# A change to a kernel

A Trainium2 kernel in raw Bass. Each change is traced through the code before it is run; then its result is given, and at the end why.

## The inputs

From the reference program:

~~~python
D_MODEL = 1024
BATCH = 1
SEQ = 256
DEPTH = 2
CTX_LEN = 256
GRID_W = 64
N_HEADS = 8
QK_NOPE = 64
QK_ROPE = 32
QK_DIM = QK_NOPE + QK_ROPE
V_DIM = 64
Q_LORA = 384
KV_LORA = 256
ROPE_BASE = 10000.0
Q_BLOCK = 128
ATTN_W = N_HEADS * V_DIM
ATTN_SCALE = QK_DIM ** -0.5
POOL_WINDOWS = (2, 4, 8, 16)
POOL_GROUPS = 4
POOL_GC = 128
POOL_W = POOL_GROUPS * POOL_GC
FFT_GROUPS = 4
FFT_GC = 128
FFT_W = FFT_GROUPS * FFT_GC
N_BRANCH = 3
OFF_Q = 0
OFF_KV = OFF_Q + Q_LORA
OFF_KR = OFF_KV + KV_LORA
OFF_POOL = OFF_KR + QK_ROPE
OFF_FFT = OFF_POOL + POOL_W
OFF_GATE = OFF_FFT + FFT_W
IN_COLS = OFF_GATE + N_BRANCH * D_MODEL
D_FF = 2816
N_EXPERTS = 8
TOP_K = 2
D_FF_EXPERT = 2816
N_DENSE = (DEPTH + 1) // 2
N_MOE = DEPTH // 2
EPS = 1e-6
kernel_name = "hybrid_mla_pool_fourier_moe_dit"
_drawn_inputs = setup_inputs
def setup_inputs(seed: int = 0) -> dict:
    key = jax.random.key(seed)
    ks = iter(jax.random.split(key, 40))
    D = D_MODEL
    def nrm(shape, scale):
        return jax.random.normal(next(ks), shape, jnp.float32) * scale
    def gain(shape):
        return 1.0 + nrm(shape, 0.02)
    return {
        'x': nrm((BATCH, SEQ, D), 1.0),
        'c': nrm((BATCH, D), 1.0),
        'ctx': nrm((BATCH, CTX_LEN, D), 1.0),
        'c_ctx': nrm((D,), 1.0),
        'w_mod': nrm((DEPTH, D, 6 * D), 0.5 * D ** -0.5),
        'b_mod': nrm((DEPTH, 6 * D), 0.02),
        'g_norm1': gain((DEPTH, D)),
        'w_in': nrm((DEPTH, D, IN_COLS), D ** -0.5),
        'b_gate': nrm((DEPTH, N_BRANCH * D), 0.02),
        'g_q': gain((DEPTH, Q_LORA)),
        'w_uq': nrm((DEPTH, Q_LORA, N_HEADS, QK_DIM), Q_LORA ** -0.5),
        'g_kv': gain((DEPTH, KV_LORA)),
        'w_ukv': nrm((DEPTH, KV_LORA, N_HEADS, QK_NOPE + V_DIM), KV_LORA ** -0.5),
        'w_pool': nrm((DEPTH, POOL_GROUPS, POOL_GC, POOL_GC), POOL_GC ** -0.5),
        's_pool': 1.0 + nrm((DEPTH, POOL_W), 0.1),
        'w_oa': nrm((DEPTH, ATTN_W, D), ATTN_W ** -0.5),
        'w_ob': nrm((DEPTH, POOL_W, D), POOL_W ** -0.5),
        'w_oc': nrm((DEPTH, FFT_W, D), FFT_W ** -0.5),
        'w_out': nrm((DEPTH, D, D), D ** -0.5),
        'g_norm2': gain((DEPTH, D)),
        'ffn_w1': nrm((N_DENSE, D, D_FF), D ** -0.5),
        'ffn_w3': nrm((N_DENSE, D, D_FF), D ** -0.5),
        'ffn_w2': nrm((N_DENSE, D_FF, D), D_FF ** -0.5),
        'moe_router': nrm((N_MOE, D, N_EXPERTS), D ** -0.5),
        'moe_bias': nrm((N_MOE, N_EXPERTS), 0.01),
        'moe_w1': nrm((N_MOE, N_EXPERTS, D, D_FF_EXPERT), D ** -0.5),
        'moe_w3': nrm((N_MOE, N_EXPERTS, D, D_FF_EXPERT), D ** -0.5),
        'moe_w2': nrm((N_MOE, N_EXPERTS, D_FF_EXPERT, D), D_FF_EXPERT ** -0.5),
        'g_final': gain((D,)),
    }
def setup_inputs(seed=0):
    import zlib
    import numpy as np
    out = dict(_drawn_inputs(seed))
    spreads = {}
    factors = {'ctx': 3.38,
     'g_norm1': 5.706,
     'b_gate': 8.0,
     'g_q': 8.0,
     'g_kv': 8.0,
     'g_norm2': 3.626,
     'moe_bias': 3.604,
     'g_final': 2.732}
    for name, (base, spread) in spreads.items():
        noise = np.random.default_rng([zlib.crc32(name.encode()), seed]).standard_normal(out[name].shape)
        drawn = base * np.exp(spread * noise) if base else spread * noise
        out[name] = __import__('jax').numpy.asarray(drawn.astype(out[name].dtype))
    for name, factor in factors.items():
        out[name] = (out[name] * factor).astype(out[name].dtype)
    return out
~~~

## The kernel

This version passes the check below. Parts that the changes do not touch are left out, as marked.

~~~python
import concourse.bass as bass
from concourse import mybir
from concourse.alu_op_type import AluOpType as ALU
ACT = mybir.ActivationFunctionType
F32 = mybir.dt.float32
F32R = mybir.dt.float32r
I32 = mybir.dt.int32
U32 = mybir.dt.uint32
AX = mybir.AxisListType.X
P = 128
D = 1024
KD = D // P
SEQ = 256
# ... lines 14 to 23 left out
KKV = KV_LORA // P
SCALE = float(QK) ** -0.5
GROUPS = 4
PAD = 8
# ... lines 28 to 33 left out
EXPERTS = 8
# ... lines 35 to 39 left out
SPLIT = 3
DIRECT = 3
DENSE_STAGE = 3
DENSE_SPLIT = 2
# ... lines 44 to 52 left out
CHUNKS = FF // CW
# ... lines 54 to 56 left out
SLOTS = 128
LINE = 512
MOE_UNITS = EXPERTS * UNITS
assert UNITS % STAGE == 0 and UNITS % SPLIT == 0 and EXPERTS % PAIR == 0
SCATTER_AT = (1, 2)
GATHER_AT = (4, 6)
def split_stream():
    tiles = []
    for layer in range(DEPTH):
# ... lines 66 to 68 left out
        if layer == 0:
            for half, ks in enumerate(DOWN):
# ... lines 71 to 74 left out
class Walk:
    def __init__(self):
        self.first, self.step, at, ends = {}, {}, 0, set()
        for key, n in split_stream():
            pair = [p for p in TOGETHER if key in p]
            step = 2 if pair else 1
            start = at - n + 1 if pair and key == pair[0][1] else at
            self.first[key], self.step[key] = start, step
            at += n
            last = start + step * (n - 1)
            ends.add(last)
# ... lines 86 to 91 left out
        self.number = {b: n + 1 for n, b in enumerate(self.marks)}
    def block(self, key, k):
        return self.first[key] + self.step[key] * k
# ... lines 95 to 100 left out
EARLY_MODS = KD
# ... lines 102 to 110 left out
def mod_plan():
    plan = {("start", 0): START_UNITS // 2, ("start", 1): START_UNITS // 2}
    plan |= {("in", 0, j): n for j, n in enumerate((1, 1, 1, 1, 1, 1, 0, 0, 0, 0, 1, 0, 1, 0))}
# ... lines 114 to 141 left out
    "gate": KD * BRANCHES, "o_full": KD * BRANCHES, "o_used": KD * BRANCHES, "y_add": 2 * KD,
    "y_hi": KD, "y_lo": KD, "x_mix": KD,
}
_CHUNKS = EXPERTS * CHUNKS
# ... lines 146 to 152 stand in the diff
def expert_steps(x):
    for c in range(CHUNKS):
        cc = x * CHUNKS + c
        for n, kind in enumerate(STEPS):
            if cc == 0 and kind == "w":
                continue
            yield (3 * cc - 1 + n if cc else n), cc, c, kind
def load_order(walk, direct_at):
    out, seen = [], set()
    def add(item):
        if item not in seen:
            seen.add(item)
            out.append(item)
    def tile(*key):
        for u in range(walk.first[key] // SPLIT_BLOCKS, walk.first[key + ("end",)] // SPLIT_BLOCKS + 1):
            add(("s", u))
    for layer in range(DEPTH):
# ... lines 170 to 173 left out
        for key in [("pool", layer), ("v", layer), ("head", layer, 0)]:
            add(("d", direct_at[key]))
        for m in range(KD * BRANCHES):
            tile("gate", layer, m)
            if m % 4 == 2 and m < 2 * (HEADS - 1):
                add(("d", direct_at[("head", layer, m // 4 + 1)]))
            add(("d", direct_at[("proj", layer, m // 2)]))
        for j in range(KD):
            tile("out", layer, j)
        if layer == 0:
            for half, ks in enumerate(DOWN):
# ... lines 185 to 191 left out
def build(nc, A):
    walk = Walk()
    direct = direct_stream()
    direct_at = {key: n for n, key in enumerate(direct)}
# ... lines 196 to 215 left out
    ones = fixed.take("ones", [P, P])
    ident = fixed.take("ident", [P, P])
    iota = fixed.take("iota", [P, P])
    before = fixed.take("before", [P, P])
# ... lines 220 to 231 left out
    router = fixed.take("router", [P, KD, EXPERTS])
    r_bias = fixed.take("r_bias", [P, EXPERTS])
# ... lines 234 to 323 left out
    htok = Region(max(ex.at, nr.at))
    htok_hi = htok.take("htok_hi", [P, 2, D], F32R)
    htok_lo = htok.take("htok_lo", [P, 2, D], F32R)
    rt_logit = htok.take("rt_logit", [P, 2, EXPERTS])
    rt_top = htok.take("rt_top", [P, 2, 8])
    rt_index = htok.take("rt_index", [P, 2, 8], U32)
    rt_indexf = htok.take("rt_indexf", [P, 2, 8])
    rt_one = htok.take("rt_one", [P, 2, 2, EXPERTS])
    rt_w = htok.take("rt_w", [P, 2, 5])
    comb = htok.take("comb", [P, 2, 2 * EXPERTS])
    mask = htok.take("mask", [P, 2, EXPERTS])
    posm = htok.take("posm", [P, 2, 2, 2 * EXPERTS])
    most = htok.take("most", [P, 1])
    most_i = htok.take("most_i", [P, 1], I32)
    sel = htok.take("sel", [P, 2, SLOTS], F32R)
    selT = htok.take("selT", [P, 2, SEQ], F32R)
    xg_hi = htok.take("xg_hi", [P, 2, KD, SLOTS], F32R)
    xg_lo = htok.take("xg_lo", [P, 2, KD, SLOTS], F32R)
    w_slot = htok.take("w_slot", [P, 2])
    xrow = htok.take("xrow", [P, D])
# ... lines 344 to 352 left out
    ps = [nc.alloc_psum_tensor(f"ps{b}", [P, 512], F32) for b in range(8)]
    def hslot(k, n):
        slots = KD * SEQ // n
        return hf[:, :, :].rearrange("p k t -> p (k t)")[:, (k % slots) * n:(k % slots) * n + n]
    sems = {}
    def S(name):
        if name not in sems:
            sems[name] = nc.alloc_semaphore(name)
        return sems[name]
# ... lines 362 to 393 left out
    def passed(name, p):
        return FIRST_PASS[name] * p
# ... lines 396 to 399 left out
    def nth(tag):
        return [t for t, _ in norms].index(tag)
# ... lines 402 to 413 left out
    def _(sp):
# ... lines 415 to 472 left out
        sp.wait_ge(S("most_ready"), 1)
# ... lines 474 to 481 left out
    def _(act):
# ... lines 483 to 508 left out
        def root(tag, first):
            n = T - first
            act.wait_ge(S("norm_var"), nth(tag) + 1)
            act.activation(std[:, 0:n // P], var[:, 0:n // P], ACT.Sqrt).then_inc(S("norm_std"), 1)
        def norm(tag, first):
# ... lines 514 to 526 left out
            def hi(k):
                act.wait_ge(S("norm_hf"), 2 * KD * nth(tag) + len(parts) * (k + 1))
                act.activation(h_hi[:, k, first:T], hslot(k, n), ACT.Copy).then_inc(S("norm_hhi"), 1)
            act.wait_ge(S("norm_coef"), 2 * nth(tag) + 2)
            for k in range(KD):
                act.wait_ge(S("norm_nt"), KD * nth(tag) + k + 1)
                if k >= slots:
                    act.wait_ge(S("norm_hlo"), KD * nth(tag) + k - slots + 1)
# ... lines 535 to 547 left out
        for layer in range(DEPTH):
            lc = c0(layer)
            if layer == 0:
# ... lines 551 to 553 left out
                for g in range(EARLY_GROUPS):
                    act.wait_ge(S("mod_rows"), g + 1)
                    act.activation(m_rows[:, g * GC:(g + 1) * GC], ps[2 + g][0:2, :], ACT.Copy).then_inc(S("m_rows"), 1)
# ... lines 557 to 559 left out
            for j, name in enumerate(TILES):
# ... lines 561 to 565 left out
                src = ps[j % 2][:, 0:T - a]
                if name.startswith("kv"):
                    dst = pkv[:, int(name[2]), a:T]
                elif name.startswith("q"):
                    dst = pq[:, int(name[1]), a:T]
                elif name.startswith("fft"):
                    dst = pf[:, int(name[3]), a:T]
                else:
                    if name == "pool0":
                        act.wait_ge(S("pads"), earlier("pads", layer) + 1)
                    dst = pool_in[:, int(name[4]), a // SEQ:2, PAD:PAD + SEQ]
                    src = src.rearrange("p (s t) -> p s t", t=SEQ)
                act.activation(dst, src, ACT.Copy).then_inc(S("in_evac"), 1)
                if name == "q2":
                    for i in range(KKV + KQ):
# ... lines 581 to 585 left out
                        rows = pkv[:, i, :] if i < KKV else pq[:, i - KKV, s0:T]
                        act.activation(lsq[:, i % 2, s0:T], rows, ACT.Square).then_inc(S("lsq"), 1)
# ... lines 588 to 592 left out
            for n in range(GROUPS * len(streams(layer))):
# ... lines 594 to 596 left out
                act.activation(fg[:, n % 2, :], ps[2 + n % 2][:, :], ACT.Copy).then_inc(S("fg"), 1)
# ... lines 598 to 601 left out
            def query_rows(h):
                act.wait_ge(S("qk_full"), qk_full(layer, "q", h))
                at = head_at(h)[0]
                act.activation(qT[at:at + NOPE, h % 2, lc:T], ps[7][at:at + NOPE, 0:T - lc], ACT.Copy).then_inc(S("qk_rows"), 1)
            def key_rows(h):
# ... lines 607 to 610 left out
                act.activation(kT[at:at + NOPE, h % 2, :], ps[7][at:at + NOPE, :], ACT.Copy).then_inc(S("qk_rows"), 1)
            for t in range(T // P):
# ... lines 613 to 615 left out
                act.activation(v_rows(t), ps[2 + t % 2][:, :], ACT.Copy).then_inc(S("v_sb"), 1)
            todo = items(layer)
            per = len(todo) // HEADS
            def exps(n):
# ... lines 620 to 623 left out
                act.activation(prob[:, n % 2, 0:keys], ps[2 + n % 2][:, 0:keys], ACT.Exp, scale=SCALE,
                               bias=stat[:, 1, n % 4:n % 4 + 1], accum_out=stat[:, 2, n % 4:n % 4 + 1])\
                    .then_inc(S("prob"), 1)
            def probs_t(n):
# ... lines 628 to 631 left out
                act.activation(pT[:, n % 2, 0:keys], ps[4 + n % 2][:, 0:keys], ACT.Copy).then_inc(S("pT"), 1)
# ... lines 633 to 660 left out
            def merged_hi(j):
                act.wait_ge(S("y_add"), earlier("y_add", layer) + KD + j + 1)
                act.activation(ym_hi[:, j, lc:T], yacc[:, j, lc:T], ACT.Copy, scale=0.5).then_inc(S("y_hi"), 1)
# ... lines 664 to 674 left out
            if layer == 0:
                def hidden_hi(i):
# ... lines 677 to 679 left out
                    act.activation(u_hi[:, i % USLOTS, :], fu[:, i % 2, :], ACT.Copy).then_inc(S("u_hi"), 1)
                for half, ks in enumerate(DOWN):
                    for i in ks:
                        split_hi(walk.units_up_to("upu", i) + 1)
                        act.wait_ge(S("walked"), walk.tile("upg", i))
                        if i == 0:
                            act.wait_ge(S("norm_hlo"), KD * nth("n2_0") + KD)
# ... lines 687 to 691 left out
                    for j in range(KD):
                        split_hi(walk.units_up_to("down", half, j) + 1)
                        if half == 1:
                            square("n1_1", 0, j)
# ... lines 696 to 705 stand in the diff
                act.wait_ge(S(f"e_in{w % STAGE}"), passed("e_in", p) + v0 * 16 + 16 * (w // STAGE + 1))
                act.wait_ge(used, passed("e_used", p) + v0 * STAGE + (w + 1))
                act.activation(ehi[:, w % SPLIT, :], estage[:, w % STAGE, :], ACT.Copy).then_inc(S("e_hi_done"), 1)
            def gathered_rows(e, x):
# ... lines 710 to 715 stand in the diff
                    act.activation(xg_hi[:, x % 2, 4 * f:4 * f + 4, :], ps[5 + f][:, :].rearrange("p (k s) -> p k s", s=SLOTS), ACT.Copy)\
                        .then_inc(S("xg_hi"), 1)
            def turned_select(e, x):
                act.wait_ge(S("st_full"), passed("st_full", p) + e + (x + 1))
                act.activation(selT[:, x % 2, :], ps[7][:, 0:SEQ], ACT.Copy).then_inc(S("selT"), 1)
                act.activation(w_slot[:, x % 2:x % 2 + 1], ps[7][:, SEQ:SEQ + 1], ACT.Copy).then_inc(S("w_slot"), 1)
            def hidden_hi(c_, pc):
                act.wait_ge(S("tr_full"), passed("tr_full", p) + c_ + (pc + 1))
                act.activation(ehT_hi[:, pc % 2, :, :], ps[2][:, pc % 2 * 256:pc % 2 * 256 + 256].rearrange("p (b s) -> p b s", s=SLOTS), ACT.Copy)\
                    .then_inc(S("ehT_hi"), 1)
            def rows_hi(e, x, v0, w):
                act.wait_ge(used, passed("e_used", p) + v0 * STAGE + (SPLIT + w + 1))
# ... lines 728 to 731 left out
                for f in range(2):
                    act.activation(y_rows[:, 2 * f:2 * f + 2, 0:SEQ], ps[3 + f][:, :].rearrange("p (a c) -> p a c", a=2), ACT.Copy,
                                   scale=w_slot[:, (x - 1) % 2:(x - 1) % 2 + 1]).then_inc(S("y_hi_e"), 1)
            def expert(e, v0, c_, x):
                for w, cc, c, kind in expert_steps(x):
                    if kind == "ga":
                        if x + 1 < EXPERTS and c == GATHER_AT[0] + 1:
                            gathered_rows(e, x + 1)
                        if x + 1 < EXPERTS and c == GATHER_AT[1] + 1:
                            gathered_hi(e, x + 1)
                            turned_select(e, x + 1)
# ... lines 743 to 748 stand in the diff
                        rows_hi(e, x, v0, w)
# ... lines 750 to 761 stand in the diff
            expert(0, 0, 0, 0)
            with act.Fori(0, EXPERTS // PAIR - 1) as e2:
                for x in (1, 2):
                    expert(e2 * PAIR, e2 * (PAIR * UNITS // STAGE), e2 * (PAIR * CHUNKS), x)
            expert(0, 0, 0, EXPERTS - 1)
            act.activation(warm[:, p:p + 1], ones[:, 0:1], ACT.Sqrt)
# ... lines 768 to 770 left out
            act.wait_ge(used, passed("e_used", p) + SPLIT + MOE_UNITS)
        def last_rows_hi(tag):
            slot = w_slot[:, (EXPERTS - 1) % 2:(EXPERTS - 1) % 2 + 1]
            for f in range(2):
                act.activation(y_rows[:, 2 * f:2 * f + 2, 0:SEQ], ps[3 + f][:, :].rearrange("p (a c) -> p a c", a=2), ACT.Copy, scale=slot)\
# ... lines 776 to 778 left out
        with act.If(most_r[0] > SLOTS):
# ... lines 780 to 786 left out
    def _(dve):
        split_at = [0]
        def split_lo(upto):
            while split_at[0] < min(upto, walk.units):
                u = split_at[0]
                dve.wait_ge(S("hi_done"), u + 1)
                dve.tensor_tensor(wlo[:, u % DENSE_SPLIT, :, :], stage[:, u % DENSE_STAGE, :].rearrange("p (b c) -> p b c", c=P),
                                  whi[:, u % DENSE_SPLIT, :, :], ALU.subtract).then_inc(S("lo_done"), 1)
                split_at[0] += 1
        def inverse_root(tag, first):
            n = T - first
            dve.wait_ge(S("norm_ss"), summed(tag))
            dve.tensor_scalar(var[:, 0:n // P], bank(tag)[:, 0:n // P], 1.0 / D, EPS, ALU.mult, ALU.add).then_inc(S("norm_var"), 1)
            dve.wait_ge(S("norm_std"), 1 * nth(tag) + 1)
            dve.reciprocal(rstd[:, 0:n // P], std[:, 0:n // P]).then_inc(S("norm_rstd"), 1)
            dve.wait_ge(S("norm_rstd"), 1 * nth(tag) + 1)
            for t in range(n // P):
                ins = dve.tensor_scalar(diag[:, t, :], ident[:, :], rstd[:, t:t + 1], None, ALU.mult)
            ins.then_inc(S("norm_diag"), 1)
        def add_square(tag, first, k):
            n = T - first
            dve.wait_ge(S("norm_sq"), KD * nth(tag) + k + 1)
# ... lines 809 to 811 left out
            dve.tensor_tensor(sq[:, 0, 0:n], sq[:, 0, 0:n], sq[:, square_slot(tag, k), 0:n], ALU.add).then_inc(S("norm_add"), 1)
        def norm(tag, first):
# ... lines 814 to 816 left out
            dve.wait_ge(S("norm_all"), nth(tag) + 1)
            if tag == "fin":
                for g in range(2):
                    dve.tensor_tensor(nt[:, g, :].rearrange("p (a t) -> p a t", a=2), xT[:, 4 * g:4 * g + 2, SEQ:T],
                                      bank(tag)[:, 0:SEQ].unsqueeze(1).to_broadcast([P, 2, SEQ]), ALU.mult).then_inc(S("fin_nt"), 1)
# ... lines 822 to 825 left out
            def lo(k):
                dve.wait_ge(S("norm_hhi"), KD * nth(tag) + k + 1)
                dve.tensor_tensor(h_lo[:, k, first:T], hslot(k, n), h_hi[:, k, first:T], ALU.subtract)\
                    .then_inc(S("norm_hlo"), 1)
            parts = 2 if first == 0 else 1
            for k in range(KD):
                if k >= 2:
                    dve.wait_ge(S("norm_hf"), 2 * KD * nth(tag) + parts * (k - 1))
                dve.tensor_tensor(nt[:, k % 2, 0:n], xT[:, k, first:T], ps[6][:, 0:n], ALU.mult).then_inc(S("norm_nt"), 1)
                if k >= 2:
                    lo(k - 2)
            lo(KD - 2)
            lo(KD - 1)
        def coefs(layer, i):
            for s in (0, 1):
# ... lines 841 to 844 left out
                dve.scalar_tensor_tensor(coef[:, 2 * layer + i, s, :], mod[:, layer, s, at:at + KD], 1.0,
                                         gains[:, 2 * layer + i, :], ALU.add, ALU.mult)\
                    .then_inc(S("norm_coef"), 1)
        def turned_mods():
            rows = ps[7][:, 0:2 * EARLY_MODS].rearrange("p (j s) -> p j s", s=2)
            for s in (0, 1):
                dve.tensor_tensor(mod[:, 0, s, 0:EARLY_MODS], rows[:, :, s], b_mod[:, 0, 0:EARLY_MODS], ALU.add).then_inc(S("mods"), 1)
        def mods(layer, first, last):
            dve.wait_ge(S("mod_unit"), unit[0])
            for s in (0, 1):
                upto = min(last, 2 * KD) if layer == 1 and s == 0 else last
                dve.tensor_tensor(mod[:, layer, s, first:upto], mod[:, layer, s, first:upto], b_mod[:, layer, first:upto],
                                  ALU.add).then_inc(S("mods"), 1)
        unit = [0]
        def cond_rows(times):
            dve.wait_ge(S("crow_t"), times)
            dve.scalar_tensor_tensor(crow[:, :, :], crow[:, :, :], 1.0, gw[:, :, :], ALU.add, ALU.mult).then_inc(S("crow"), 1)
            dve.wait_ge(S("crow"), times)
        def mod_units(*key):
            for _ in range(mod_plan().get(key, 0)):
                u = unit[0]
                if u < START_UNITS:
                    if u % (START_UNITS // 2) == 0:
                        dve.wait_ge(S(f"start_in{u // (START_UNITS // 2)}"), 16 * START_UNITS // 2)
                    rows = mw_b[:, u, :]
                else:
                    at = u - START_UNITS
                    dve.wait_ge(S(f"mod_in{at % 2}"), 16 * (at // 2 + 1))
                    rows = gw[:, at % 2, :]
# ... lines 874 to 876 left out
                for s in mod_streams(layer, j):
                    dst = rows if s == 1 else junk[key[0]][:, :]
                    ins = dve.scalar_tensor_tensor(dst, rows, 0.5, crow[:, s, :], ALU.mult, ALU.mult,
# ... lines 880 to 900 left out
        for layer in range(DEPTH):
            lc = c0(layer)
            norm(f"n1_{layer}", 0)
            for j, name in enumerate(TILES):
# ... lines 905 to 921 left out
                if name == "fft2":
# ... lines 923 to 927 left out
                    for i in range(KKV + KQ):
                        s0 = 0 if i < KKV else lc
                        rows = pkv[:, i, :] if i < KKV else pq[:, i - KKV, s0:T]
# ... lines 931 to 960 left out
            def row_max(n):
                _, _, keys = todo[n]
                dve.wait_ge(S("s_full"), earlier("s_full", layer) + n + 1)
                dve.tensor_reduce(stat[:, 0, n % 4:n % 4 + 1], ps[2 + n % 2][:, 0:keys], AX, ALU.max).then_inc(S("max"), 1)
# ... lines 965 to 1022 left out
            def merged_lo(j):
                dve.wait_ge(S("y_hi"), earlier("y_hi", layer) + j + 1)
                dve.scalar_tensor_tensor(ym_lo[:, j, lc:T], yacc[:, j, lc:T], 0.5, ym_hi[:, j, lc:T], ALU.mult, ALU.subtract)\
# ... lines 1026 to 1032 left out
            for j in range(KD):
# ... lines 1034 to 1037 left out
                for s in streams(layer):
                    at = s * SEQ
                    ins = dve.scalar_tensor_tensor(xT[:, j, at:at + SEQ], ps[4 + j % 2][:, at - lc:at - lc + SEQ],
                                                   mod[:, layer, s, 2 * KD + j:2 * KD + j + 1],
                                                   xT[:, j, at:at + SEQ], ALU.mult, ALU.add)
# ... lines 1043 to 1052 left out
            if layer == 0:
                for half, ks in enumerate(DOWN):
                    for i in ks:
# ... lines 1056 to 1063 left out
                        dve.tensor_tensor(u_lo[:, i % USLOTS, :], fu[:, i % 2, :], u_hi[:, i % USLOTS, :], ALU.subtract)\
# ... lines 1065 to 1068 left out
                    for j in range(KD):
# ... lines 1070 to 1075 left out
                        for s in (0, 1):
                            at = s * SEQ
                            ins = dve.scalar_tensor_tensor(xT[:, j, at:at + SEQ], ps[4 + j % 2][:, at:at + SEQ],
                                                           mod[:, 0, s, 5 * KD + j:5 * KD + j + 1],
                                                           xT[:, j, at:at + SEQ], ALU.mult, ALU.add)
# ... lines 1081 to 1085 left out
                coefs(1, 1)
        chain = [0]
        def step(ins):
            chain[0] += 1
# ... lines 1090 to 1112 stand in the diff
            for t in range(2):
                step(dve.tensor_scalar(rt_w[:, t, 2:3], rt_w[:, t, 1:2], 1.0, None, ALU.add))
                step(dve.reciprocal(rt_w[:, t, 3:4], rt_w[:, t, 2:3]))
                step(dve.tensor_tensor(rt_w[:, t, 4:5], rt_w[:, t, 1:2], rt_w[:, t, 3:4], ALU.mult))
                step(dve.tensor_scalar(comb[:, t, 0:EXPERTS], rt_one[:, t, 0, :], rt_w[:, t, 3:4], None, ALU.mult))
                step(dve.scalar_tensor_tensor(comb[:, t, 0:EXPERTS], rt_one[:, t, 1, :], rt_w[:, t, 4:5], comb[:, t, 0:EXPERTS], ALU.mult, ALU.add))
        def experts(p):
            def lo(v0, w):
                dve.wait_ge(S("e_hi_done"), passed("e_hi_done", p) + v0 * STAGE + (w + 1))
                dve.tensor_tensor(elo[:, w % SPLIT, :], estage[:, w % STAGE, :], ehi[:, w % SPLIT, :], ALU.subtract)\
                    .then_inc(S("e_lo_done"), 1)
            def select(e, x):
                if x or p:
# ... lines 1126 to 1131 stand in the diff
                    dve.tensor_tensor(xg_lo[:, x % 2, 4 * f:4 * f + 4, :], ps[5 + f][:, :].rearrange("p (k s) -> p k s", s=SLOTS),
                                      xg_hi[:, x % 2, 4 * f:4 * f + 4, :], ALU.subtract).then_inc(S("xg_lo"), 1)
            def hidden_lo(c_, pc):
                dve.wait_ge(S("ehT_hi"), passed("ehT_hi", p) + c_ + (pc + 1))
                dve.tensor_tensor(ehT_lo[:, pc % 2, :, :], ps[2][:, pc % 2 * 256:pc % 2 * 256 + 256].rearrange("p (b s) -> p b s", s=SLOTS),
                                  ehT_hi[:, pc % 2, :, :], ALU.subtract).then_inc(S("ehT_lo"), 1)
            def rows_lo(e, x):
                slot = w_slot[:, (x - 1) % 2:(x - 1) % 2 + 1]
                dve.wait_ge(S("w_slot"), passed("w_slot", p) + e + x)
                for f in range(2):
                    dve.wait_ge(S("y_hi_e"), passed("y_hi_e", p) + e * 2 + (2 * x + f - 1))
                    dve.scalar_tensor_tensor(y_rows[:, 4 + 2 * f:6 + 2 * f, 0:SEQ], ps[3 + f][:, :].rearrange("p (a c) -> p a c", a=2), slot,
                                             y_rows[:, 2 * f:2 * f + 2, 0:SEQ], ALU.mult, ALU.subtract).then_inc(S("y_lo_e"), 1)
            def add_rows(e, x, k4):
                dve.wait_ge(S("sc_full"), passed("sc_full", p) + e * 4 + (4 * x + k4 + 1))
                for i in range(2):
                    kk = 2 * k4 + i
                    dve.scalar_tensor_tensor(xT[:, kk, SEQ:T], ps[5 + k4 % 2][:, i * SEQ:(i + 1) * SEQ],
                                             mod[:, 1, 1, 5 * KD + kk:5 * KD + kk + 1], xT[:, kk, SEQ:T],
                                             ALU.mult, ALU.add).then_inc(S("x_add"), 1)
            def expert(e, v0, c_, x):
                for w, cc, c, kind in expert_steps(x):
                    if kind == "ga":
# ... lines 1155 to 1157 left out
                        if x + 1 < EXPERTS and c == GATHER_AT[1] + 1:
                            gathered_lo(e, x + 1)
                        if cc >= 1:
                            hidden_lo(c_, cc - 1)
                    if kind == "gb":
                        dve.wait_ge(S("et"), passed("et", p) + c_ + (cc + 1))
                        dve.tensor_tensor(eu[:, cc % 2, :], et[:, cc % 2, :], ps[cc % 2][:, CW:2 * CW], ALU.mult).then_inc(S("eu"), 1)
                    if kind == "w" and c == 0:
                        rows_lo(e, x)
                    if kind == "w" and x + 1 < EXPERTS and c == SCATTER_AT[1] + 1:
                        select(e, x + 1)
                    if w + SPLIT < MOE_UNITS:
# ... lines 1170 to 1181 stand in the diff
            expert(0, 0, 0, 0)
            with dve.Fori(0, EXPERTS // PAIR - 1) as e2:
                for x in (1, 2):
                    expert(e2 * PAIR, e2 * (PAIR * UNITS // STAGE), e2 * (PAIR * CHUNKS), x)
# ... lines 1186 to 1188 left out
        def last_rows_lo(tag):
            slot = w_slot[:, (EXPERTS - 1) % 2:(EXPERTS - 1) % 2 + 1]
            for f in range(2):
                dve.wait_ge(S(f"{tag}_hi"), f + 1)
                dve.scalar_tensor_tensor(y_rows[:, 4 + 2 * f:6 + 2 * f, 0:SEQ], ps[3 + f][:, :].rearrange("p (a c) -> p a c", a=2), slot,
                                         y_rows[:, 2 * f:2 * f + 2, 0:SEQ], ALU.mult, ALU.subtract).then_inc(S(f"{tag}_lo"), 1)
        def last_adds(tag):
            for k4 in range(KD // 2):
                dve.wait_ge(S(f"{tag}_sc"), k4 + 1)
                for i in range(2):
                    kk = 2 * k4 + i
                    dve.scalar_tensor_tensor(xT[:, kk, SEQ:T], ps[5 + k4 % 2][:, i * SEQ:(i + 1) * SEQ],
                                             mod[:, 1, 1, 5 * KD + kk:5 * KD + kk + 1], xT[:, kk, SEQ:T],
                                             ALU.mult, ALU.add).then_inc(S(f"{tag}_add"), 1)
        most_r = []
        experts(0)
        with dve.If(most_r[0] > SLOTS):
# ... lines 1206 to 1212 left out
    def _(pool):
# ... lines 1214 to 1219 left out
        for layer in range(DEPTH):
# ... lines 1221 to 1226 left out
            pool.wait_ge(S("norm_hlo"), KD * nth(f"n1_{layer}") + KD)
            pool.memset(pool_in[:, :, :, :], 0.0).then_inc(S("pads"), 1)
            n = [0]
            def step(ins):
                n[0] += 1
                ins.then_inc(S("win"), 1)
                pool.wait_ge(S("win"), earlier("win", layer) + n[0])
# ... lines 1234 to 1236 left out
            for g in range(GROUPS):
                pool.wait_ge(S("in_evac"), earlier("in_evac", layer) + 5 + GROUPS + g + 1)
                rows = pool_in[:, g, s0:2, :]
                src = rows
                for a in range(g + 1):
                    reach = 1 << a
                    start = (2 << a) - 1
                    dst = win[:, a % 2, s0:2, :]
                    step(pool.tensor_tensor(dst[:, :, start:PW], src[:, :, start:PW], src[:, :, start - reach:PW - reach], ALU.add))
                    src = dst
                at = PAD + (1 << g) - 1
                dst = win[:, (g + 1) % 2, s0:2, 0:SEQ]
                for s in range(s0, 2):
                    step(pool.tensor_tensor(win[:, (g + 1) % 2, s, 0:SEQ], win[:, g % 2, s, at:at + SEQ], inv_n[:, g, :], ALU.mult))
                if g == 0:
                    pool.wait_ge(S("lnorm"), earlier("lnorm", layer) + KKV + KQ)
                pool.tensor_tensor(mixed[:, 0, g, lc:T].rearrange("p (s t) -> p s t", t=SEQ), dst, rows[:, :, PAD:PAD + SEQ], ALU.subtract)\
# ... lines 1254 to 1261 left out
    def _(pe):
        at = [0]
        def block_passes(out, key, k, rhs_hi, rhs_lo, first, last):
# ... lines 1265 to 1269 left out
            hi, lo = whi[:, u % DENSE_SPLIT, i, :], wlo[:, u % DENSE_SPLIT, i, :]
            pe.matmul(out, hi, rhs_hi, start=first, stop=False)
# ... lines 1272 to 1302 left out
        def added_squares(tag, first):
            pe.wait_ge(S("norm_add"), added(tag, KD - 2))
            sum_squares(tag, first, 0, True, False)
            pe.wait_ge(S("norm_sq"), KD * nth(tag) + KD)
            sum_squares(tag, first, KD - 1, False, True).then_inc(S("norm_ss"), 1)
        def everywhere(tag, first):
            pe.wait_ge(S("norm_diag"), nth(tag) + 1)
# ... lines 1310 to 1319 left out
        for layer in range(DEPTH):
            lc = c0(layer)
            for j, name in enumerate(TILES):
# ... lines 1323 to 1328 left out
                for k in range(KD):
                    if j == 0:
                        pe.wait_ge(S("norm_hlo"), KD * nth(f"n1_{layer}") + k + 1)
# ... lines 1332 to 1412 left out
            def scores(n):
                h, q, keys = todo_a[n]
                rows = head_at(h)[2]
# ... lines 1416 to 1501 left out
            if layer == 0:
                for half, ks in enumerate(DOWN):
                    for i in ks:
# ... lines 1505 to 1511 left out
                        for w, k in order:
                            if i == 0:
                                pe.wait_ge(S("norm_hlo"), KD * nth("n2_0") + k + 1)
                            block_passes(ps[2 * w + i % 2][:, :], (("upg", "upu")[w], i), k, h_hi[:, k, :], h_lo[:, k, :], k == 0, k == KD - 1)
                    for j in range(KD):
# ... lines 1517 to 1520 left out
                        for n, i in enumerate(ks):
                            if j == 0:
                                pe.wait_ge(S("u_lo"), i + 1)
                            block_passes(ps[4 + j % 2][:, :], ("down", half, j), n, u_hi[:, i % USLOTS, :], u_lo[:, i % USLOTS, :], n == 0, n == len(ks) - 1)
                added_squares("n1_1", 0)
                everywhere("n1_1", 0)
# ... lines 1527 to 1563 stand in the diff
                        if f == 0:
                            pe.wait_ge(S("sel"), passed("sel", p) + e * 2 + 2 * (x + 1))
                        if x >= 2:
                            pe.wait_ge(S("x_add"), passed("x_add", p) + e * KD + KD * (x - 1))
                        for t in range(2):
                            for n, rows in enumerate((htok_hi, htok_lo)):
                                ins = pe.matmul(ps[5 + f][:, :], sel[:, t, :], rows[:, t, f * 512:f * 512 + 512],
# ... lines 1571 to 1582 stand in the diff
                    pe.wait_ge(S("selT"), passed("selT", p) + e + x)
                    pe.wait_ge(S("w_slot"), passed("w_slot", p) + e + x)
                for t in range(2):
                    pe.transpose(ps[7][:, t * P:(t + 1) * P], sel[:, t, :].bitcast(F32), ident[:, :])
                for t in range(2):
                    ins = pe.matmul(ps[7][:, SEQ:SEQ + 1], sel[:, t, :].bitcast(F32), one_of(comb[:, t, :], e, x), start=(t == 0), stop=(t == 1))
                ins.then_inc(S("st_full"), 1)
            def turn(c_, pc):
                pe.wait_ge(S("eu"), passed("eu", p) + c_ + (pc + 1))
                for i in range(2):
                    ins = pe.transpose(ps[2][:, pc % 2 * 256 + i * P:pc % 2 * 256 + (i + 1) * P], eu[:, pc % 2, i * P:(i + 1) * P], ident[:, :])
                ins.then_inc(S("tr_full"), 1)
            def split_unit(v0, w):
                pe.wait_ge(S("e_lo_done"), passed("e_lo_done", p) + v0 + (STAGE + w + 1))
                return ehi[:, w % SPLIT, :], elo[:, w % SPLIT, :]
            def up(cc, x, v0, w, second):
                hi, lo = split_unit(v0, w)
                for i in range(4):
                    kk = i + 4 * second
                    o = ps[cc % 2][:, :]
                    cols = slice(i * 512, i * 512 + 512)
                    pe.matmul(o, xg_hi[:, x % 2, kk, :], hi[:, cols], start=(kk == 0), stop=False)
                    pe.matmul(o, xg_hi[:, x % 2, kk, :], lo[:, cols], start=False, stop=False)
                    ins = pe.matmul(o, xg_lo[:, x % 2, kk, :], hi[:, cols], start=False, stop=(kk == KD - 1))
                ins.then_inc(used, 1)
            def down(c_, pc, c, v0, w):
                hi, lo = split_unit(v0, w)
                pe.wait_ge(S("ehT_lo"), passed("ehT_lo", p) + c_ + (pc + 1))
                for i in range(2):
                    a_hi, a_lo = ehT_hi[:, pc % 2, i, :], ehT_lo[:, pc % 2, i, :]
                    first, last = c == 0 and i == 0, c == CHUNKS - 1 and i == 1
                    for f in range(2):
                        cols = slice(i * D + f * 512, i * D + f * 512 + 512)
                        pe.matmul(ps[3 + f][:, :], a_hi, hi[:, cols], start=first, stop=False)
                        pe.matmul(ps[3 + f][:, :], a_hi, lo[:, cols], start=False, stop=False)
                    for f in range(2):
                        cols = slice(i * D + f * 512, i * D + f * 512 + 512)
                        ins = pe.matmul(ps[3 + f][:, :], a_lo, hi[:, cols], start=False, stop=last)
                ins.then_inc(used, 1)
            def scatter(e, x, fills):
# ... lines 1623 to 1625 left out
                for k4 in fills:
                    if k4 < 2:
                        pe.wait_ge(S("xg_lo"), passed("xg_lo", p) + e * 2 + (2 * x + k4 + 1))
# ... lines 1629 to 1634 left out
                        pe.matmul(o, y_rows[:, kk // 2, at:at + P], selT[:, (x - 1) % 2, :], start=True, stop=False)
                        ins = pe.matmul(o, y_rows[:, 4 + kk // 2, at:at + P], selT[:, (x - 1) % 2, :], start=False, stop=True)
                    ins.then_inc(S("sc_full"), 1)
            def expert(e, v0, c_, x):
# ... lines 1639 to 1650 stand in the diff
                    else:
                        if c == 1:
                            if x >= 1:
                                pe.wait_ge(S("y_lo_e"), passed("y_lo_e", p) + e * 2 + 2 * x)
                            elif p == 1:
                                pe.wait_ge(S("fx_lo"), 2)
                        down(c_, cc - 1, (c - 1) % CHUNKS, v0, w)
                        if x >= 1 and c in SCATTER_AT:
# ... lines 1659 to 1666 stand in the diff
            with pe.Fori(0, EXPERTS // PAIR - 1) as e2:
                for x in (1, 2):
                    expert(e2 * PAIR, e2 * (PAIR * UNITS), e2 * (PAIR * CHUNKS), x)
            expert(0, 0, 0, EXPERTS - 1)
# ... lines 1671 to 1688 left out
        def last_squares(k):
            pe.wait_ge(S("norm_sq"), KD * nth("fin") + k + 1)
# ... lines 1691 to 1695 left out
        with pe.If(most_r[0] > SLOTS):
# ... lines 1697 to 1706 left out
def _constants():
# ... lines 1708 to 1728 left out
    for g, w in enumerate((2, 4, 8, 16)):
# ... lines 1730 to 1732 left out
    out = {
        "ones": np.ones((P, P)), "ident": np.eye(P), "iota": np.tile(np.arange(P), (P, 1)),
        "before": np.triu(np.ones((P, P)), 1), "rope": rope, "dft_c": dft_c, "dft_l": dft_l, "inv_n": inv_n,
# ... lines 1736 to 1840 left out
~~~

## The check

Each version is built for the chip and then run in the instruction-level simulator with its race detector on. The run must end, and the outputs must be finite and agree with the reference within bounds. A version can fail by a data race, a semaphore race, a deadlock, NaN or inf, wrong values, a read of memory that it has not written, or a refusal by the build. The simulator fills memory that was never written with NaN and refuses most reads of bytes that still belong to an earlier tile.

## Change 1, to the kernel above

~~~diff
--- before.py
+++ after.py
@@ -146,7 +146,7 @@
 FIRST_PASS = {
     "e_in": 16 * MOE_UNITS // STAGE, "e_hi_done": MOE_UNITS, "e_lo_done": MOE_UNITS, "e_used": MOE_UNITS,
     "et": _CHUNKS, "eu": _CHUNKS, "tr_full": _CHUNKS, "ehT_hi": _CHUNKS, "ehT_lo": _CHUNKS,
-    "sel": 2 * EXPERTS, "ga_full": 2 * EXPERTS, "xrow": 2 * EXPERTS, "gt_full": 2 * EXPERTS, "xg_hi": 2 * EXPERTS, "xg_lo": 2 * EXPERTS,
+    "sel": 2 * EXPERTS, "ga_full": 2 * EXPERTS, "xrow": 2 * (EXPERTS - 1), "gt_full": 2 * EXPERTS, "xg_hi": 2 * EXPERTS, "xg_lo": 2 * EXPERTS,
     "st_full": EXPERTS, "selT": EXPERTS, "w_slot": EXPERTS,
     "y_hi_e": 2 * (EXPERTS - 1), "y_lo_e": 2 * (EXPERTS - 1), "sc_full": 4 * (EXPERTS - 1), "x_add": KD * (EXPERTS - 1),
 }
@@ -696,10 +696,8 @@
         for n in range(8):
             act.wait_ge(S("ht_full"), n + 1)
             dst = (htok_hi, htok_lo)[n // 4]
-            act.activation(dst[:, n // 2 % 2, n % 2 * 512:n % 2 * 512 + 512], ps[n % 2][:, :], ACT.Copy).then_inc(S("htok"), 1)
+            act.activation(dst[:, n // 2 % 2, n % 2 * 512:n % 2 * 512 + 512], ps[n % 4][:, :], ACT.Copy).then_inc(S("htok"), 1)
         act.sem_inc(S("e_used"), SPLIT)
-        act.wait_ge(S("rt_diff"), 2)
-        act.activation(rt_w[:, :, 1], rt_w[:, :, 0], ACT.Exp).then_inc(S("rt_exp"), 1)
         def experts(p):
             used = S("e_used")
             def hi(v0, w):
@@ -710,6 +708,10 @@
                 for f in range(2):
                     act.wait_ge(S("ga_full"), passed("ga_full", p) + e * 2 + (2 * x + f + 1))
                     act.activation(xrow[:, f * 512:f * 512 + 512], ps[5 + f][:, :], ACT.Copy).then_inc(S("xrow"), 1)
+            def first_hi(f):
+                act.wait_ge(S("ga_full"), passed("ga_full", p) + f + 1)
+                act.activation(xg_hi[:, 0, 4 * f:4 * f + 4, :], ps[3 + f][:, :].rearrange("p (k s) -> p k s", s=SLOTS), ACT.Copy)\
+                    .then_inc(S("xg_hi"), 1)
             def gathered_hi(e, x):
                 for f in range(2):
                     act.wait_ge(S("gt_full"), passed("gt_full", p) + e * 2 + (2 * x + f + 1))
@@ -743,6 +745,8 @@
                         if cc >= 1:
                             hidden_hi(c_, cc - 1)
                     if kind == "gb":
+                        if x == 0 and c == 2:
+                            turned_select(e, x)
                         act.wait_ge(used, passed("e_used", p) + v0 * STAGE + (SPLIT + w + 1))
                         act.activation(et[:, cc % 2, :], ps[cc % 2][:, 0:CW], ACT.Silu).then_inc(S("et"), 1)
                     if kind == "w" and c == 0:
@@ -750,12 +754,13 @@
                     if w + SPLIT < MOE_UNITS:
                         hi(v0, w + SPLIT)
             hi(0, 0)
-            gathered_rows(0, 0)
-            hi(0, 1)
-            gathered_hi(0, 0)
-            for w in range(2, SPLIT):
+            for f in range(2):
+                first_hi(f)
+            for w in range(1, SPLIT):
                 hi(0, w)
-            turned_select(0, 0)
+            if p == 0:
+                act.wait_ge(S("rt_diff"), 1)
+                act.activation(rt_w[:, :, 1], rt_w[:, :, 0], ACT.Exp).then_inc(S("rt_exp"), 1)
             if p == 0:
                 act.wait_ge(S("most_ready"), 1)
                 most_r.append(act.value_load(most_i[0:1, 0:1], min_val=0, max_val=SEQ))
@@ -1090,23 +1095,27 @@
             ins.then_inc(S("rt_step"), 1)
             dve.wait_ge(S("rt_step"), chain[0])
         dve.wait_ge(S("lg_full"), 1)
+        step(dve.tensor_tensor(rt_logit[:, :, :], ps[7][:, 0:2 * EXPERTS].rearrange("p (t e) -> p t e", t=2),
+                               r_bias[:, :].unsqueeze(1).to_broadcast([P, 2, EXPERTS]), ALU.add))
         for t in range(2):
-            step(dve.tensor_tensor(rt_logit[:, t, :], ps[(7, 3)[t]][:, 0:EXPERTS], r_bias[:, :], ALU.add))
             step(dve.max(rt_top[:, t, :], rt_logit[:, t, :]))
             step(dve.max_index(rt_index[:, t, :], rt_top[:, t, :], rt_logit[:, t, :]))
-            step(dve.tensor_copy(rt_indexf[:, t, :], rt_index[:, t, :]))
-            for r in range(2):
-                step(dve.tensor_scalar(rt_one[:, t, r, :], iota[:, 0:EXPERTS], rt_indexf[:, t, r:r + 1], None, ALU.is_equal))
-            dve.tensor_tensor(rt_w[:, t, 0:1], rt_top[:, t, 1:2], rt_top[:, t, 0:1], ALU.subtract).then_inc(S("rt_diff"), 1)
-            dve.tensor_tensor(mask[:, t, :], rt_one[:, t, 0, :], rt_one[:, t, 1, :], ALU.add).then_inc(S("mask"), 1)
+        step(dve.tensor_copy(rt_indexf[:, :, :], rt_index[:, :, :]))
+        step(dve.tensor_tensor(rt_one[:, :, :, :], iota[:, 0:EXPERTS].unsqueeze(1).unsqueeze(1).to_broadcast([P, 2, 2, EXPERTS]),
+                               rt_indexf[:, :, 0:2].unsqueeze(3).to_broadcast([P, 2, 2, EXPERTS]), ALU.is_equal))
+        dve.tensor_tensor(mask[:, :, :], rt_one[:, :, 0, :], rt_one[:, :, 1, :], ALU.add).then_inc(S("mask"), 1)
+        dve.tensor_tensor(rt_w[:, :, 0:1], rt_top[:, :, 1:2], rt_top[:, :, 0:1], ALU.subtract).then_inc(S("rt_diff"), 1)
+        dve.wait_ge(S("mask"), 1)
         step(dve.memset(posm[:, :, :, :], -1.0))
         dve.wait_ge(S("cnt_full"), 1)
         place = posm[:, 0, :, 0:EXPERTS]
         step(dve.scalar_tensor_tensor(place, ps[7][:, 32:48].rearrange("p (t e) -> p t e", t=2), 1.0, mask[:, :, :], ALU.add, ALU.mult))
         step(dve.tensor_scalar(place, place, 1.0, None, ALU.subtract))
-        step(dve.tensor_scalar(posm[:, 1, :, 0:EXPERTS], place, float(SLOTS), None, ALU.subtract))
-        step(dve.tensor_reduce(most[:, :], ps[7][:, 48:56], AX, ALU.max))
-        dve.tensor_copy(most_i[:, :], most[:, :]).then_inc(S("most_ready"), 1)
+        def most_of_all():
+            step(dve.tensor_scalar(posm[:, 1, :, 0:EXPERTS], place, float(SLOTS), None, ALU.subtract))
+            dve.wait_ge(S("most_full"), 1)
+            step(dve.tensor_reduce(most[:, :], ps[4][:, 0:EXPERTS], AX, ALU.max))
+            dve.tensor_copy(most_i[:, :], most[:, :]).then_inc(S("most_ready"), 1)
         def combine():
             dve.wait_ge(S("rt_exp"), 1)
             step(dve.memset(comb[:, :, :], 0.0))
@@ -1126,6 +1135,9 @@
                     dve.wait_ge(S("st_full"), passed("st_full", p) + e + x)
                 for t in range(2):
                     dve.tensor_scalar(sel[:, t, :], iota[:, :], one_of(posm[:, p, t, :], e, x), None, ALU.is_equal).then_inc(S("sel"), 1)
+            def first_lo(f):
+                dve.wait_ge(S("gt_full"), passed("gt_full", p) + f + 1)
+                dve.tensor_copy(xg_lo[:, 0, 4 * f:4 * f + 4, :], ps[5 + f][:, :].rearrange("p (k s) -> p k s", s=SLOTS)).then_inc(S("xg_lo"), 1)
             def gathered_lo(e, x):
                 for f in range(2):
                     dve.wait_ge(S("xg_hi"), passed("xg_hi", p) + e * 2 + (2 * x + f + 1))
@@ -1170,12 +1182,15 @@
                         lo(v0, w + SPLIT)
             select(0, 0)
             if p == 0:
+                most_of_all()
+            lo(0, 0)
+            for f in range(2):
+                first_lo(f)
+            for w in range(1, SPLIT):
+                lo(0, w)
+            if p == 0:
                 combine()
                 dve.sem_inc(S("comb"), 1)
-            lo(0, 0)
-            gathered_lo(0, 0)
-            for w in range(1, SPLIT):
-                lo(0, w)
             if p == 0:
                 dve.wait_ge(S("most_ready"), 1)
                 most_r.append(dve.value_load(most_i[0:1, 0:1], min_val=0, max_val=SEQ))
@@ -1527,37 +1542,50 @@
         for k in range(KD):
             pe.wait_ge(S("norm_hf"), 2 * KD * nth("n2_1") + k + 1)
             for t in range(2):
-                ins = pe.matmul(ps[(7, 3)[t]][:, 0:EXPERTS], hslot(k, SEQ)[:, t * P:(t + 1) * P], router[:, k, :], start=(k == 0), stop=(k == KD - 1))
+                ins = pe.matmul(ps[7][:, t * EXPERTS:(t + 1) * EXPERTS], hslot(k, SEQ)[:, t * P:(t + 1) * P], router[:, k, :],
+                                start=(k == 0 and t == 0), stop=(k == KD - 1 and t == 1))
         ins.then_inc(S("lg_full"), 1)
         def rows_by_token(fills):
             for n in fills:
                 part, t, f = n // 4, n // 2 % 2, n % 2
-                if n >= 2:
-                    pe.wait_ge(S("htok"), n - 1)
+                if n >= 4:
+                    pe.wait_ge(S("htok"), n - 3)
                 else:
                     pe.wait_ge(S("o_used"), earlier("o_used", 1) + NM)
                 src = (h_hi, h_lo)[part][:, :, :].bitcast(F32)
                 for i in range(4):
-                    ins = pe.transpose(ps[n % 2][:, i * P:(i + 1) * P], src[:, 4 * f + i, SEQ + t * P:SEQ + (t + 1) * P], ident[:, :])
+                    ins = pe.transpose(ps[n % 4][:, i * P:(i + 1) * P], src[:, 4 * f + i, SEQ + t * P:SEQ + (t + 1) * P], ident[:, :])
                 ins.then_inc(S("ht_full"), 1)
         pe.wait_ge(S("norm_hhi"), KD * nth("n2_1") + KD)
         rows_by_token(range(4))
-        pe.wait_ge(S("mask"), 2)
+        pe.wait_ge(S("norm_hlo"), KD * nth("n2_1") + KD)
+        rows_by_token(range(4, 6))
+        pe.wait_ge(S("mask"), 1)
         pe.matmul(ps[7][:, 32:40], before[:, :], mask[:, 0, :], start=True, stop=True)
         pe.matmul(ps[7][:, 40:48], before[:, :], mask[:, 1, :], start=True, stop=False)
-        pe.matmul(ps[7][:, 40:48], ones[:, :], mask[:, 0, :], start=False, stop=True)
-        pe.matmul(ps[7][:, 48:56], ones[:, :], mask[:, 0, :], start=True, stop=False)
-        pe.matmul(ps[7][:, 48:56], ones[:, :], mask[:, 1, :], start=False, stop=True).then_inc(S("cnt_full"), 1)
-        pe.wait_ge(S("norm_hlo"), KD * nth("n2_1") + KD)
-        rows_by_token(range(4, 8))
-        pe.wait_ge(S("htok"), 8)
-        pe.wait_ge(S("most_ready"), 1)
+        pe.matmul(ps[7][:, 40:48], ones[:, :], mask[:, 0, :], start=False, stop=True).then_inc(S("cnt_full"), 1)
+        pe.matmul(ps[4][:, 0:EXPERTS], ones[:, :], mask[:, 0, :], start=True, stop=False)
+        pe.matmul(ps[4][:, 0:EXPERTS], ones[:, :], mask[:, 1, :], start=False, stop=True).then_inc(S("most_full"), 1)
+        rows_by_token(range(6, 8))
         def experts(p):
             used = S("e_used")
             if p == 1:
                 pe.wait_ge(S("fx_add"), KD)
             else:
                 pe.sem_inc(S("sc_full"), 4)
+            def first_gather():
+                pe.wait_ge(S("sel"), passed("sel", p) + 2)
+                for f in range(2):
+                    if p == 0 and f == 1:
+                        pe.wait_ge(S("most_ready"), 1)
+                    for n, rows in enumerate((htok_hi, htok_lo)):
+                        if p == 0 and f == 0:
+                            pe.wait_ge(S("htok"), 4 * (n + 1))
+                        for k in range(4):
+                            for t in range(2):
+                                ins = pe.matmul(ps[3 + 2 * n + f][:, k * SLOTS:(k + 1) * SLOTS], rows[:, t, (4 * f + k) * P:(4 * f + k + 1) * P], sel[:, t, :],
+                                                start=(t == 0), stop=(t == 1))
+                        ins.then_inc(S(("ga_full", "gt_full")[n]), 1)
             def gather(e, x, part):
                 for f in range(2):
                     if part == 0:
@@ -1571,12 +1599,13 @@
                                                 start=(t == 0 and n == 0), stop=(t == 1 and n == 1))
                         ins.then_inc(S("ga_full"), 1)
                     else:
-                        pe.wait_ge(S("xrow"), passed("xrow", p) + e * 2 + (2 * x + f + 1))
+                        pe.wait_ge(S("xrow"), passed("xrow", p) + e * 2 + (2 * x + f - 1))
                         for k in range(4):
                             ins = pe.transpose(ps[5 + f][:, k * SLOTS:(k + 1) * SLOTS], xrow[:, (4 * f + k) * P:(4 * f + k + 1) * P], ident[:, :])
                         ins.then_inc(S("gt_full"), 1)
-                if part == 0:
-                    return
+                if part == 1:
+                    turned_select(e, x)
+            def turned_select(e, x):
                 if x == 0 and p == 0:
                     pe.wait_ge(S("comb"), 1)
                 else:
@@ -1639,12 +1668,17 @@
                 for w, cc, c, kind in expert_steps(x):
                     if kind == "ga":
                         if c == 0:
-                            pe.wait_ge(S("xg_hi"), passed("xg_hi", p) + e * 2 + 2 * (x + 1))
-                            pe.wait_ge(S("xg_lo"), passed("xg_lo", p) + e * 2 + 2 * (x + 1))
+                            pe.wait_ge(S("xg_hi"), passed("xg_hi", p) + e * 2 + (2 * (x + 1) if x else 1))
+                            pe.wait_ge(S("xg_lo"), passed("xg_lo", p) + e * 2 + (2 * (x + 1) if x else 1))
                         if cc >= 2:
                             pe.wait_ge(S("eu"), passed("eu", p) + c_ + (cc - 1))
                         up(cc, x, v0, w, 0)
                     elif kind == "gb":
+                        if cc == 0:
+                            pe.wait_ge(S("xg_hi"), passed("xg_hi", p) + 2)
+                            pe.wait_ge(S("xg_lo"), passed("xg_lo", p) + 2)
+                        if x == 0 and c == 2:
+                            turned_select(e, x)
                         if cc >= 1:
                             turn(c_, cc - 1)
                         up(cc, x, v0, w, 1)
@@ -1659,8 +1693,7 @@
                             scatter(e, x, (0, 1) if c == SCATTER_AT[0] else (2, 3))
                         if x + 1 < EXPERTS and c in GATHER_AT:
                             gather(e, x + 1, GATHER_AT.index(c))
-            gather(0, 0, 0)
-            gather(0, 0, 1)
+            first_gather()
             if p == 0:
                 most_r.append(pe.value_load(most_i[0:1, 0:1], min_val=0, max_val=SEQ))
             expert(0, 0, 0, 0)
~~~

### Trace

1. Hunks in diff order.
- `FIRST_PASS`: "xrow" goes from 16 to `2 * (EXPERTS - 1)` = 14.
- ACT token rows: source `ps[n % 2]` becomes `ps[n % 4]`; the Exp moves later and waits `rt_diff` 1.
- ACT `first_hi`: reads ps[3], ps[4], writes `xg_hi[:, 0]`. `turned_select` moves to expert 0's gb step, c == 2.
- ACT prologue: hi(0,0), `first_hi` twice, hi 1..2, then the Exp.
- DVE router: one logit add for both tokens from ps[7] columns 0:16; merged copy, is_equal, mask and diff; `most_of_all` reads ps[4] after `most_full`.
- DVE `first_lo`: copies ps[5], ps[6] into `xg_lo[:, 0]`; prologue reordered, `combine` later.
- PE: router logits all in ps[7]; `rows_by_token` rotates over ps[0..3]; counts split between ps[7] and ps[4]; `first_gather` writes ps[3], ps[5], ps[4], ps[6]; the wait on `htok` 8 before `experts` is removed.
- PE `gather`: xrow target shifts by 2; `turned_select` is its own function; expert 0's ga waits one half, gb waits both.

2. Router logits share a bank: does t = 1 lose its sum? Order is k=0 t=0 with `start=(k == 0 and t == 0)`, then k=0 t=1 without start. The first clears the bits of the whole 2 KiB bank, so t = 1's columns 8:16 find clear bits and overwrite; later k accumulate. The Trainium skill's PSUM page names this idiom as sound (first flag only on the first matmul in the bank, disjoint columns). `lg_full` follows the last matmul.

3. DVE router chain. The add covers [P,2,8] from ps[7] 0:16. `max` and `max_index` run per t, each behind `step`. The is_equal takes iota broadcast to [P,2,2,8] against `rt_indexf[:, :, 0:2]`, so element (t, r, e) compares e with index r of token t, as the removed lines did. Mask increments once; PE and DVE both wait for 1. `rt_diff` rises once, and ACT waits for 1. Counts agree.

4. Counts. PE waits `mask` 1 before writing ps[7] 32:48; the logit read finished behind a `step` ahead of the mask. Group 32:40 is a single matmul, then 40:48 starts anew and accumulates; both hold. ps[4] 0:8 is start then accumulate. `most_full` releases `tensor_reduce`, and `most_ready` follows that step.

5. Token rows, by hand. Units n = 0..3 use ps[0..3] after `o_used`. Units 4 and 5 wait `htok` 1 and 2, so ps[0], ps[1] have been evacuated. Units 6 and 7 wait `htok` 3 and 4, then write ps[2], ps[3]. ACT's n = 7 waits `ht_full` 8 and reads `ps[n % 4]` = ps[3], then raises `htok` to 8. Within this rotation each reuse is guarded.

6. `first_gather`, p = 0, f = 0, n = 0. Waits: `sel` 2, then `pe.wait_ge(S("htok"), 4 * (n + 1))` = 4. Output: `ps[3 + 2 * n + f]` = ps[3], four column blocks of 128, the whole bank. The input `htok_hi` is covered, since units 0..3 fill it. But is ACT's read of unit 7 in that same ps[3] finished? That needs `htok` 8. `htok` 4 was already met before unit 7's own transposes.

7. Does `sel` 2 close it indirectly? `select(0, 0)` has x = 0 and p = 0, so it skips the `st_full` wait. The DVE instructions ahead of it wait on `lg_full`, `rt_step`, `mask` and `cnt_full`. `cnt_full` is raised by PE before `rows_by_token(range(6, 8))`, and none of these depends on ACT's n = 7 copy. `most_ready` is waited only at f == 1. `sc_full` is PE's own increment. The removed `pe.wait_ge(S("htok"), 8)` was the order here, and now 8 is waited only at n = 1, after the ps[3] matmuls.

8. So PE's transposes of unit 7 into ps[3] are followed by PE matmuls into ps[3] with nothing ordering the latter after ACT's `act.activation(dst..., ps[3])`. ACT must clear units 4, 5, 6 and 7 one by one, while PE has only to reach `sel` 2. Same bank, all quadrants, two engines: the PSUM page calls simultaneous access a bank collision, and the overwrite can also land before the read. This holds as an unordered pair on every schedule, whatever the actual timing.

9. The other banks of `first_gather`. ps[5] at n = 1 waits htok 8, and its earlier users lie upstream of the norm. ps[4] at f = 1 waits `most_ready`, after the reduce. ps[6] was read in the norm's nt products, and `norm_hlo` was waited. These close. For p = 1, `fx_add` precedes the gather.

10. Deadlock in the prologue? ACT: hi(0,0), then ga_full 1 and 2. PE's f = 1 needs `most_ready`; DVE gives it in `most_of_all` straight after select, needing only `most_full`, which PE issued earlier. DVE lo(0,0) needs ACT's hi(0,0), then gt_full 1 and 2. ACT's Exp waits `rt_diff`, long met; `combine` follows. No cycle.

11. Counters. Expert 1's `gather` waits xrow 2*1+f−1 = f+1, and ACT's first `gathered_rows` is x = 1, so 1 and 2; 7 experts give 14, matching the constant. `xg_hi` and `xg_lo` still rise 2 for x = 0. `st_full` 1 now comes at gb, c = 2; `select(0, 1)` sits at w with c = 3, later, so it is met. PE's turn of the selection waits `comb`, which DVE raises in its prologue.

12. `down` writes ps[3], ps[4] only after PE's gb wait on `xg_hi` 2, so `first_hi`'s reads are done. The hi and lo parts of the gathered rows are exact selections, so `tensor_copy` into `xg_lo` replaces the subtraction soundly.

13. Weighing: arithmetic, counters and wait order hold; the one open place is ps[3], written by the first matmuls of `first_gather` under `htok` 4 while ACT's unit-7 copy needs `htok` 8. Possible wrong values in `htok_lo` would be a consequence of the same pair. The forecast is that the race detector reports it first.

Verdict before the run: it fails with a data race (chance of passing: 4 in 100).

### Result

The version failed with a data race.

~~~text
PsumBankConflict: PSUM bank conflict (core 0): Activation READ(ps3) and the earlier PE WRITE(ps3) both use PSUM bank 3, partitions 0-31, and nothing orders them: the earlier instruction is PE instruction #4663 and engine Activation is only synchronized with PE instructions through #4655.
Prior Instruction I-13913 :  PE Matmult out=[dt.float32@ps3_set+384:[[512, 128], [1, 128]]] in=[dt.float32r@sel_140_set+128:[[256, 128], [1, 128]], dt.float32r@htok_hi_127_set+1408:[[2048, 128], [1, 128]]] start_tensor_calc=False stop_tensor_calc=True tile_size=(128, 128) tile_position=(0, 0)  update:S[ga_full]++1
Current Instruction I-2947 : ACT Activation wait:S[ht_full]>=8 out=[dt.float32r@htok_lo_128_set+1536:[[2048, 128], [1, 512]]] in=[dt.float32@ps3_set:[[512, 128], [1, 512]], 0, 1, 0] func=ActivationFunctionType.Copy  update:S[htok]++1
~~~

## Trying a fix

Steps 6 to 8 found this fault: ACT's unit-7 copy reads ps3 into `htok_lo` offset 1536 after `ht_full` 8, and PE #4663, the k = 3, t = 1 matmul of `first_gather`, follows only `htok` 4. ACT is synchronized through #4655. PE must wait for `htok` 8 first.

~~~diff
--- before.py
+++ after.py
@@ -1581,5 +1581,5 @@
                     for n, rows in enumerate((htok_hi, htok_lo)):
                         if p == 0 and f == 0:
-                            pe.wait_ge(S("htok"), 4 * (n + 1))
+                            pe.wait_ge(S("htok"), 8)
                         for k in range(4):
                             for t in range(2):
~~~

`htok` reaches 8 only when ACT has finished reading unit 7 from ps[3], so all eight matmuls of the first block then follow that read. ACT needs only `ht_full` 8 for it, which PE raises before `experts`, so no cycle arises, and no count changes. The rotation, direct gather and later selection stay. The remaining risk is a second fault in the moved selection or counters, which the traced waits appear to cover. Chance of passing: 86 in 100.

The patched version passed the check.

The run confirms that waiting for `htok` 8 orders the first gather after ACT's last row copy, and it shows no second fault; the patched version was not run on a chip. The patch cures the fault. It gives up the overlap of the first high-part product with ACT's copies of units 4 to 7. Another place to mend, not run here, is the bank: one outside the rotation for that product, with `first_hi` reading it.

## Why change 1 failed

The rule is the Trainium skill's, on its PSUM page: two engines in one bank and quadrant must be ordered by a semaphore, for the hardware does not arbitrate. In the passing kernel the rows used only ps[0] and ps[1], the gather wrote `ps[5 + f]`, and the full-count wait on `htok` stood before it. A chip could suffer a collision or an overwritten row (not run).

The trace in hindsight. The forecast was right, and by the right cause. Steps 6 to 8 decided it, step 7 by showing that `sel` 2 does not depend on ACT's last row copy. Step 9 rested on left-out lines for the earlier users of ps[5] and for `fx_add`. The pass of the patched version, which keeps the merged router, the counters and the reordered prologue, bears out steps 2 to 4 and 10 to 12 for the simulator only. The new "xrow" constant of step 11 counts only where `p` is 1, since `passed` multiplies it by `p`, and nothing printed shows that the inputs of the run take that second pass.

To carry over. When a rotation over PSUM banks is widened and a full-count wait is moved later, list the last reader of each newly used bank and check that the next writer is ordered after that read, by its own wait or through a chain of other waits.
